# A change to a kernel

A Trainium2 kernel in raw Bass. Each change is traced through the code before it is run; then its result is given, and at the end why.

## The inputs

From the reference program:

~~~python
D_MODEL = 1024
BATCH = 1
SEQ = 256
DEPTH = 2
ATTN_HEAD_DIM = 64
ATTN_HEADS = D_MODEL // 256
ATTN_V_DIM = 2 * ATTN_HEAD_DIM
ATTN_QK_WIDTH = ATTN_HEADS * 2 * ATTN_HEAD_DIM
ATTN_V_WIDTH = ATTN_HEADS * ATTN_V_DIM
Q_BLOCK = 128
ROPE_THETA = 10000.0
SSM_GROUP_CH = 16
SSM_GROUPS = D_MODEL // 32
SSM_WIDTH = SSM_GROUPS * SSM_GROUP_CH
SSM_STATE = 64
SSM_DT_MIN = 1e-3
SSM_DT_MAX = 1e-1
N_BRANCHES = 2
OFF_K = ATTN_QK_WIDTH
OFF_V = OFF_K + ATTN_QK_WIDTH
OFF_U = OFF_V + ATTN_V_WIDTH
OFF_G = OFF_U + SSM_WIDTH
IN_WIDTH = OFF_G + N_BRANCHES * D_MODEL
D_FF = 256 * ((8 * D_MODEL // 3 + 255) // 256)
N_EXPERTS = 8
TOP_K = 2
MOE_BLOCK = 256
RMS_EPS = 1e-6
kernel_name = "hybrid_diffattn_s5_moe_encoder"
_drawn_inputs = setup_inputs
def setup_inputs(seed: int = 0) -> dict:
    key = jax.random.key(seed)
    ks = iter(jax.random.split(key, 40))
    f32 = jnp.float32
    n_dense = (DEPTH + 1) // 2
    n_moe = DEPTH // 2
    def nrm(shape, scale):
        return jax.random.normal(next(ks), shape, f32) * scale
    def gain(shape):
        return 1.0 + nrm(shape, 0.02)
    ssm_p = (DEPTH, 2, SSM_GROUPS, SSM_STATE)
    n_idx = jnp.arange(SSM_STATE, dtype=f32)
    return {
        "x": nrm((BATCH, SEQ, D_MODEL), 1.0),
        "norm_mix": gain((DEPTH, D_MODEL)),
        "w_in": nrm((DEPTH, D_MODEL, IN_WIDTH), D_MODEL ** -0.5),
        "attn_lambda": nrm((DEPTH, 4, ATTN_HEAD_DIM), 0.1),
        "attn_subln": gain((DEPTH, ATTN_V_DIM)),
        "ssm_lam_re": -0.5 + nrm(ssm_p, 0.01),
        "ssm_lam_im": math.pi * n_idx + nrm(ssm_p, 0.01),
        "ssm_log_dt": jax.random.uniform(next(ks), (DEPTH, 2, SSM_GROUPS), f32,
                                         math.log(SSM_DT_MIN), math.log(SSM_DT_MAX)),
        "ssm_b_re": nrm((DEPTH, 2, SSM_GROUPS, SSM_STATE, SSM_GROUP_CH), (2 * SSM_GROUP_CH) ** -0.5),
        "ssm_b_im": nrm((DEPTH, 2, SSM_GROUPS, SSM_STATE, SSM_GROUP_CH), (2 * SSM_GROUP_CH) ** -0.5),
        "ssm_c_re": nrm((DEPTH, 2, SSM_GROUPS, SSM_GROUP_CH, SSM_STATE), (2 * SSM_STATE) ** -0.5),
        "ssm_c_im": nrm((DEPTH, 2, SSM_GROUPS, SSM_GROUP_CH, SSM_STATE), (2 * SSM_STATE) ** -0.5),
        "ssm_d": nrm((DEPTH, SSM_WIDTH), 1.0),
        "w_glu": nrm((DEPTH, SSM_WIDTH, SSM_WIDTH), SSM_WIDTH ** -0.5),
        "w_branch": nrm((DEPTH, N_BRANCHES, ATTN_V_WIDTH, D_MODEL), ATTN_V_WIDTH ** -0.5),
        "w_out": nrm((DEPTH, D_MODEL, D_MODEL), D_MODEL ** -0.5),
        "norm_ffn": gain((DEPTH, D_MODEL)),
        "ffn_w1": nrm((n_dense, D_MODEL, D_FF), D_MODEL ** -0.5),
        "ffn_w3": nrm((n_dense, D_MODEL, D_FF), D_MODEL ** -0.5),
        "ffn_w2": nrm((n_dense, D_FF, D_MODEL), D_FF ** -0.5),
        "moe_router": nrm((n_moe, D_MODEL, N_EXPERTS), D_MODEL ** -0.5),
        "moe_w1": nrm((n_moe, N_EXPERTS, D_MODEL, D_FF), D_MODEL ** -0.5),
        "moe_w3": nrm((n_moe, N_EXPERTS, D_MODEL, D_FF), D_MODEL ** -0.5),
        "moe_w2": nrm((n_moe, N_EXPERTS, D_FF, D_MODEL), D_FF ** -0.5),
        "norm_final": gain((D_MODEL,)),
    }
def setup_inputs(seed=0):
    import zlib
    import numpy as np
    out = dict(_drawn_inputs(seed))
    spreads = {}
    factors = {}
    for name, (base, spread) in spreads.items():
        noise = np.random.default_rng([zlib.crc32(name.encode()), seed]).standard_normal(out[name].shape)
        drawn = base * np.exp(spread * noise) if base else spread * noise
        out[name] = __import__('jax').numpy.asarray(drawn.astype(out[name].dtype))
    for name, factor in factors.items():
        out[name] = (out[name] * factor).astype(out[name].dtype)
    return out
~~~

## The kernel

This version passes the check below. Parts that the changes do not touch are left out, as marked.

~~~python
import math
import concourse.bass as bass
from concourse import mybir
from contextlib import ExitStack
P = 128
SEQ, D = 256, 1024
TH = SEQ // P
KD = D // P
HEADS, HD = 4, 64
WA = HEADS * 2 * HD
NGATE = 2
IN_WIDTH = 4 * WA + NGATE * D
# ... lines 13 to 15 left out
PAIRS, GC, NS = 16, 16, 64
DUOS, CHUNKS = 8, 64
# ... lines 18 to 22 left out
MIX_TILES, FFN_TILES = 25, 3 * NCH
# ... lines 24 to 27 left out
C_ID, C_TRI, C_ONE, C_IOTA, C_SEL, C_COS, C_SIN = 0, 128, 256, 384, 513, 641, 705
# ... lines 29 to 31 left out
W_IN_COLUMN = {"q": 0, "k": 1, "v": 2, "u": 3, "g0": 4, "g1": 5, "g2": 6, "g3": 7}
W_IN_ORDER = (("u", "v", "q", "k", "g0", "g1", "g2", "g3"),) * 2
LOOP_PROJ = ((0, 1, 2, 3, 4, 5, 6, 7),) * 2
# ... lines 35 to 56 left out
def expert_order():
    steps = []
    for c in range(NEC):
        if c + 1 == NEC:
            steps.append([("w1a", c + 1), ("w1b", c + 1), ("w3a", c + 1), ("w2", c), ("w3b", c + 1)])
        elif c + 2 == NEC:
# ... lines 63 to 72 left out
        self.eng, self.sem, self.n, self.turn, self.per = eng, sem, 0, None, 0
# ... lines 74 to 78 left out
        self.turn, self.per, self.start = turn, per, self.n
# ... lines 80 to 84 left out
def build(nc, x, norm_mix, w_in, attn_lambda, attn_subln, ssm_lam_re, ssm_lam_im, ssm_log_dt, ssm_b_re, ssm_b_im,
# ... lines 86 to 91 left out
    with ctx:
        def sb(name, shape, dt=f32):
            return ctx.enter_context(nc.sbuf_tensor(name, shape, dt))
        def sem(name):
            return ctx.enter_context(nc.semaphore(name))
# ... lines 97 to 129 left out
        ident = cst[:, C_ID:C_ID + P]
        xn = qk[:, :, :, :].rearrange("p a t c -> p (a t c)").rearrange("p (t d) -> p t d", t=TH)
        gain = areg[:, :, :].rearrange("p t c -> p (t c)")
        gflat = gates[:, :, :, :].rearrange("p t g d -> p (t g d)")
# ... lines 134 to 143 stand in the diff
        wtab = [area(LOOP + 512 * i, 512).rearrange("p (r c) -> p r c", r=2) for i in range(2)]
        php = [area(LOOP + 1024, P), area(LOOP + 1024 + P, P), php_last[:, 0:P], php_last[:, P:2 * P]]
        decay = [area(LOOP + 1280 + 256 * i, 256).rearrange("p (j c) -> p j c", j=4) for i in range(2)]
        rot2 = area(LOOP + 1792, 512).rearrange("p (r c) -> p r c", r=2)
        zs = area(LOOP + 2304, 512).rearrange("p (r c) -> p r c", r=2)
        po1 = area(LOOP + 2816, 512).rearrange("p (r c) -> p r c", r=2)
        po2 = area(LOOP + 3328, 512).rearrange("p (r c) -> p r c", r=2)
        xst = [area(LOOP + 3840 + 520 * i, 520).rearrange("p (r e c) -> p r e c", r=2, e=2) for i in range(2)]
        def powers(ap):
            return ap.rearrange("p (r q d h) -> p r q d h", r=2, q=PAIRS, d=2)
        braw, bbar = powers(area(0, 1024)), powers(area(TMP + 2048, 1024))
# ... lines 155 to 162 stand in the diff
        coef = area(15616, 256).rearrange("p (k r c) -> p k r c", k=4, r=2)
# ... lines 164 to 172 stand in the diff
        PJ, PY, PV, TR = banks[0:2], banks[2:4], banks[4:6], banks[6:8]
        raw_full = [sem(f"raw_full{i}") for i in range(RAWS)]
        hi_ready, lo_ready, tile_used = sem("hi_ready"), sem("lo_ready"), sem("tile_used")
# ... lines 176 to 194 left out
        b_part, b_ready, c_ready = sem("b_part"), sem("b_ready"), sem("c_ready")
        kdiag_ready, kc_full, kc_ready, cbm_in = sem("kdiag_ready"), sem("kc_full"), sem("kc_ready"), sem("cbm_in")
        gelu_ready, chan_full = sem("gelu_ready"), sem("chan_full")
# ... lines 198 to 203 stand in the diff
                                                                     sem("gate_ready"), sem("m_ready"), sem("x_added"))
        qk_t_ready, u_ready, lam_ready, lam_exp = sem("qk_t_ready"), sem("u_ready"), sem("lam_ready"), sem("lam_exp")
        h_full, g_ready, h_done, ht_tr, ht_hi_ready, ht_lo_ready = (sem("h_full"), sem("g_ready"), sem("h_done"), sem("ht_tr"),
# ... lines 207 to 237 left out
        def moe_full_value(j, turn):
            s = moe_slot(j)
            base = raw_uses(s, T_MOE) if s < 3 else 0
            first = min(i for i in range(FFN_TILES) if moe_slot(i) == s)
            short = 16 * sum(1 for h in HALVED if raw_slot(h) == s) if s < 3 else 0
            return turn * (32 * FFN_TILES // RAWS) + (32 * (base + (j - first) // RAWS + 1) - short)
# ... lines 244 to 248 left out
        def row(i, n=1):
            return gflat[0:64, i * P:(i + n) * P]
        lamv = gflat[:, 4 * P:8 * P].rearrange("p (l a b c) -> p l a b c", l=2, a=2, b=2)
        lamp = gflat[:, 26 * P:28 * P].rearrange("p (j c) -> p j c", c=HD)
# ... lines 253 to 260 left out
        u_rows = ureg[:, :, :].rearrange("p t c -> p (t c)").rearrange("p (g t c) -> p g t c", g=2 * PAIRS, t=TH)
# ... lines 262 to 269 left out
        for name, n in TURN.items():
            if name != "par" and name[1:] in AT_ORDER:
                free_at[name] = (at_lo_ready, name[0] * AT_PER_LAYER + AT_ORDER[name[1:]] + 1)
            elif name[1] == "sc":
# ... lines 274 to 280 left out
        def wait_read(eng, name):
            s, v = free_at[name]
            eng.wait_ge(s, v)
# ... lines 284 to 288 left out
        def loop_tile(l):
            return T_MIX[l] + 16 - len(LOOP_PROJ[l])
        def loop_proj(l, s):
            k = LOOP_PROJ[l].index(s)
            return loop_tile(l) + k, 8 - len(LOOP_PROJ[l]) // 2 + k // 2, k % 2
# ... lines 294 to 297 left out
        def piece(start, size):
            return gflat[:, start:start + size]
        cols = piece(256, 48).rearrange("p (a t e) -> p a t e", a=2, t=2)
        zero_row = gflat[0:1, 1024:1024 + D]
# ... lines 302 to 331 left out
        KC_LOADS = 16 * 16
# ... lines 333 to 345 left out
        def product(tt, own, dst, src, j0, re, im, temps, conj):
            def num(i, q0, q1):
                n = par[:, i, j0 + 2 * q0:j0 + 2 * q1].rearrange("p (q d) -> p q d", d=2)
                return n.unsqueeze(3).broadcast_to([P, q1 - q0, 2, GC])
            def source(r, q0, q1):
                return next(aps[r][:, q0 - a:q1 - a] for a, b, aps in src if a <= q0 and q1 <= b)
            t1, t2 = temps
            for q0, q1, _ in dst:
                for r in range(2):
                    tt(t1[:, r, q0:q1], source(r, q0, q1), num(re, q0, q1), MUL)
                for r in range(2):
                    last = tt(t2[:, r, q0:q1], source(1 - r, q0, q1), num(im, q0, q1), MUL)
            own.step(last)
            for q0, q1, aps in dst:
                tt(aps[0], t1[:, 0, q0:q1], t2[:, 0, q0:q1], ADD if conj else SUB)
                last = tt(aps[1], t1[:, 1, q0:q1], t2[:, 1, q0:q1], SUB if conj else ADD)
            own.step(last)
        def phasors(eng, own, l, temps, squares, first, end):
# ... lines 364 to 378 left out
            if first == 1:
# ... lines 380 to 382 left out
            for power in range(first, end):
# ... lines 384 to 411 left out
        def _(sp):
            sp.dma_start(cst[:, C_ID:C_ID + P], consts[:, C_ID:C_ID + P]).then_inc(ident_in, 16)
            for j in range(2):
                sp.dma_start(xres[64 * j:64 * j + 64, :, :],
                             x[0, :, :].rearrange("(c j t) d -> j c t d", j=2, t=TH)[j, :, :, :]).then_inc(x_in, 16)
            def load(slot, parts):
                for dst, src in parts:
                    sp.dma_start(dst, src).then_inc(raw_full[slot], 16)
            def split_k(slot, w, k0, c0, n):
                kk = TW // n
                dst = raw[:, slot, :].rearrange("p (k c) -> p k c", c=n)
                src = w[k0 * P:(k0 + kk) * P, c0:c0 + n].rearrange("(k p) c -> p k c", p=P)
# ... lines 424 to 432 left out
            def static_tile(t, parts):
                slot = raw_slot(t)
                if t >= 3:
                    sp.wait_ge(lo_ready, t - 2)
                if t in HALVED:
                    (dst, src), rest = parts(slot)
                    sp.dma_start(dst, src).then_inc(half_in, 16)
# ... lines 440 to 442 left out
            def expert_tile(j, here, after):
# ... lines 444 to 452 left out
                elif kind[:2] == "w2":
                    load(s, split_k(s, m2, c * EC // P + (2 if kind == "w2b" else 0), 0, D))
                else:
# ... lines 456 to 466 stand in the diff
                for n in (W_IN_COLUMN[name] for name in W_IN_ORDER[l]):
                    for kh in range(2):
                        if t == loop_tile(l) + 3:
                            inner_moves(l)
                            sp.wait_ge(half_scores, 8 * l + 1)
                        static_tile(t, lambda s: split_k(s, w_in[l, :, :], 4 * kh, 512 * n, 512))
                        t += 1
                        if t == 2:
                            sp.dma_start(cst[:, C_TRI:C_END], consts[:, C_TRI:C_END]).then_inc(loads, 16)
                for b, n in ((None, 0), (0, 0), (0, 1), (1, 0), (1, 1)):
                    if l == 1 and (b, n) == (1, 1):
                        sp.wait_ge(chan_full, 2 * TH)
# ... lines 479 to 492 left out
            with sp.Fori(0, NCH - 1) as c:
                for i, (kind, ahead) in enumerate((("a", 1), ("b", 1), ("c", 0))):
                    slot = raw_slot(T_FFN0 + 2 + i)
                    sp.wait_ge(lo_ready, 3 * c + (T_FFN0 + 2 + i - 2))
                    if kind == "c":
                        dst = raw[:, slot, :].rearrange("p (f c) -> p f c", c=D)
                        for f in range(2):
                            sp.dma_start(dst[:, f, :], f2[bass.ds(c * FC + f * P, P), :]).then_inc(raw_full[slot], 16)
                    else:
                        k0 = 0 if kind == "a" else 4
                        dst = raw[:, slot, :].rearrange("p (k w c) -> p k w c", w=2, c=FC)
                        for j, w in enumerate((f1, f3)):
                            src = w[k0 * P:(k0 + 4) * P, bass.ds(c * FC + FC, FC)].rearrange("(k p) c -> p k c", p=P)
                            sp.dma_start(dst[:, :, j, :], src).then_inc(raw_full[slot], 16)
            static_tile(T_MIX1 - 1, lambda s: ffn_parts(s, "c", NCH - 1, f1, f3, f2))
            mixer(1)
            def expert(turn, here, after):
                for j in range(AHEAD, FFN_TILES + AHEAD):
# ... lines 511 to 515 left out
                    sp.wait_ge(lo_ready, turn * FFN_TILES + (T_MOE + j - RAWS + 1))
# ... lines 517 to 521 left out
            with sp.Fori(0, NE - 1) as e:
                expert(e, e, e + 1)
            sp.wait_ge(routed, 1)
            last = sp.value_load(table[0:1, 0:1], min_val=NE - 1, max_val=MAXB - 1)
            def expert_of(b):
                return sp.value_load(table[0:1, bass.ds(b - (NE - 2), 1)], min_val=0, max_val=NE - 1)
            with sp.If(last > NE - 1):
                with sp.Fori(NE - 1, last) as b:
                    expert(b, expert_of(b), expert_of(b + 1))
            expert(last, expert_of(last), None)
            for th in range(TH):
                sp.wait_ge(left_ready, th + 1)
                sp.wait_ge(final_ready, th + 1)
                for j in range(2):
                    sp.dma_start(out[0, :, :].rearrange("(c j t) d -> j t c d", j=2, t=TH)[j, th, :, :],
                                 xn[64 * j:64 * j + 64, th, :]).then_inc(stored, 16)
            sp.wait_ge(stored, 64)
        @block.tensor
        def _(pe):
            def mm(o, a, b, start, stop):
                return pe.matmul(o, a, b, start=start, stop=stop)
            def three(o, a_hi, a_lo, b_hi, b_lo, start, stop):
                mm(o, a_hi, b_hi, start, False)
                mm(o, a_hi, b_lo, False, False)
                return mm(o, a_lo, b_hi, False, stop)
# ... lines 547 to 551 left out
            def transposes(name, sources):
                bank = open_turn(name)
                for i, src in enumerate(sources):
                    rows = src.shape[0]
                    last = pe.transpose(bank[:, i * rows:(i + 1) * rows], src, ident[0:rows, 0:rows])
                last.then_inc(tr_full, 1)
            def proj(t, l, i, k0, first, last, between=None, rows=None, near_end=None):
                pe.wait_ge(lo_ready, t + 1)
                s = t % SPLITS
                for th in range(TH):
                    if rows is not None:
                        pe.wait_ge(at_lo_ready, at_count(l, rows[0], rows[1][th]))
                    if first and i == PJ_PER_LAYER - 1:
                        pe.wait_ge(x_added, 8 * l + th + 1)
                    elif first and i > 0:
                        pe.wait_ge(pj_free[th], pj_read(l, i - 1))
                    for k in range(4):
                        if near_end is not None and th == 1 and k == 3:
                            near_end()
                        m = three(PJ[th][:, :], at_hi[:, k0 + k, th * P:(th + 1) * P], at_lo[:, k0 + k, th * P:(th + 1) * P],
                                  hi[:, s, k * 512:(k + 1) * 512], lo[:, s, k * 512:(k + 1) * 512],
                                  first and k == 0, last and k == 3)
# ... lines 574 to 578 left out
            def first_proj():
                for half in range(2):
                    pe.wait_ge(half_lo if half == 0 else lo_ready, 1)
                    for th in range(TH):
                        if half == 0:
                            pe.wait_ge(at_lo_ready, at_count(0, "x", (0, 2)[th]))
                        elif th == 1:
# ... lines 586 to 597 left out
                    transposes((l, kind, 2 * th + n), [xn[:, th, (4 * n + i) * P:(4 * n + i + 1) * P] for i in range(4)])
            def merged_t(l, n):
                for th in range(TH):
                    pe.wait_ge(m_ready, 4 * l + 2 * n + th + 1)
# ... lines 602 to 625 stand in the diff
                    o = PY[q // 8][:, (q % 8) * 64:(q % 8) * 64 + 64]
                    for d in range(2):
                        for r in range(2):
# ... lines 629 to 639 stand in the diff
                    pe.wait_ge(loads, 16)
                pe.wait_ge(b_part, l + 1)
# ... lines 642 to 661 stand in the diff
                    m.then_inc(kc_full, 1)
            def channels(l):
                pe.wait_ge(gelu_ready, 2 * l + 2)
                for th in range(TH):
                    for j in range(2):
                        i = 2 * j + th
                        for q4 in range(4):
                            o = PV[th][32 * q4:32 * q4 + 32, :].rearrange("p (k j c) -> p k j c", k=4, j=2)
                            m = mm(o[:, :, j, :], cst[:, C_SEL + 32 * i:C_SEL + 32 * i + 32],
                                   s4.rearrange("p (k q c) -> p k q c", k=4, q=4)[:, :, q4, :], True, True)
                    m.then_inc(chan_full, 1)
            def states_numbers_t(l):
                pe.wait_ge(c_in, C_LOADS * (l + 1))
                for g in range(4):
                    bank = open_turn((l, "ct", g))
                    for i in range(4):
                        for odd in range(2):
                            m = mm(bank[64 * odd:64 * odd + 64, 64 * i:64 * i + 64], craw[g // 2][:, 4 * (g % 2) + i, :],
                                   ident.rearrange("p (j g h) -> p j g h", g=2, h=GC)[:, :, odd, :], True, True)
                    m.then_inc(tr_full, 1)
            def scores(l, j, c):
# ... lines 683 to 686 left out
                mm(bank[:, c * SEQ:(c + 1) * SEQ], q_t[c][:, h, th * P:(th + 1) * P],
                   k_t[:, h, :], True, True).then_inc(tr_full if c else half_scores, 1)
            def weights_t(l, j):
                pe.wait_ge(w_ready, 8 * l + j + 1)
                bank = open_turn((l, "o", j))
                for i in range(2):
                    m = pe.transpose(bank[:, i * P:(i + 1) * P], wdiff[:, i * P:(i + 1) * P], ident)
                m.then_inc(wt_tr, 1)
            def head_out(l, j):
                bank, h = TR[TURN[(l, "o", j)] % 2], j // 2
                pe.wait_ge(wt_ready, 8 * l + j + 1)
                for i in range(2):
                    m = mm(bank[:, 2 * P:3 * P], wdiff_t[:, i, :], vreg[:, i, h * P:(h + 1) * P], i == 0, i == 1)
                m.then_inc(tr_full, 1)
            def after_first(l):
                def work():
                    s5_out(l, 7)
# ... lines 704 to 706 left out
            def mixer(l):
# ... lines 708 to 711 left out
                else:
                    proj(t, l, 0, 0, True, False, lambda: norm_t(l, "x", 1), rows=("x", (0, 2)))
# ... lines 714 to 719 left out
                pe.wait_ge(pj_free[1], pj_read(l, 0))
                for g in range(2):
                    bank = open_turn((l, "u", g))
# ... lines 723 to 730 stand in the diff
                for i in range(2, 8 - len(LOOP_PROJ[l]) // 2):
                    proj(t + 2 * i, l, i, 0, True, False)
                    proj(t + 2 * i + 1, l, i, 4, False, True)
# ... lines 734 to 737 left out
                pe.wait_ge(rot_ready, 4 * l + 4)
                for th in range(TH):
                    transposes((l, "k", th), heads_of(qk[:, 1, :, :], th))
# ... lines 741 to 758 stand in the diff
                wait_read(pe, (l, "k", 1))
                wait_read(pe, (l, "q", 1))
# ... lines 761 to 783 stand in the diff
                    pe.wait_ge(a_ready, 2 * l + 2)
                    for th in range(TH):
                        transposes((l, "a", th), heads_of(areg, th))
# ... lines 787 to 791 left out
                proj(t + 16, l, 8, 4, True, True, rows=("sa", (0, 1)), near_end=attention_t)
# ... lines 793 to 812 left out
            for n in range(2):
                mm(PV[n][:, :], ident[0:32, 0:1].broadcast_to([32, P]), gain[0:32, n * 512:(n + 1) * 512],
# ... lines 815 to 843 left out
            def hidden_t2(done):
                pe.wait_ge(h_done, done)
                for th in range(TH):
                    for f in range(2):
                        m = pe.transpose(TR[0][:, f * SEQ + th * P:f * SEQ + (th + 1) * P],
                                         v_flat[:, (2 + th) * FC + f * P:(2 + th) * FC + (f + 1) * P], ident)
# ... lines 850 to 862 left out
            def last_down2(tile):
# ... lines 864 to 866 left out
                for n in range(2):
                    for th in range(TH):
# ... lines 869 to 874 left out
                        elif th == 0:
# ... lines 876 to 889 left out
            def keep_running(bank, n):
                for _ in range(n):
                    mm(bank[:, 0:448], ident, cst[:, C_TRI:C_TRI + 1].broadcast_to([P, 448]), True, True)
            def logits(half):
                for th in range(TH):
                    for k in range(4 * half, 4 * half + 4):
                        for i, a in enumerate((at_hi, at_lo)):
                            m = mm(PY[0][:, th * 16:(th + 1) * 16], a[:, k, th * P:(th + 1) * P], router_parts[:, k, :],
# ... lines 898 to 909 left out
            bank = PY[1]
            tri, ones = cst[:, C_TRI:C_TRI + P], cst[:, C_ONE:C_ONE + P]
            mm(bank[:, 0:8], tri, sel[:, 0, :], True, True)
            mm(bank[:, 8:16], tri, sel[:, 1, :], True, False)
            mm(bank[:, 8:16], ones, sel[:, 0, :], False, True)
            mm(bank[:, 16:24], ones, sel[:, 0, :], True, False)
            mm(bank[:, 16:24], ones, sel[:, 1, :], False, True).then_inc(pos_full, 1)
            def gather():
                for half in range(2):
                    for src, bank, signal in ((xn_hi, banks[4 + half], first_hi), (xn_lo, banks[6 + half], xe_full)):
                        for k in range(4):
                            c0 = (4 * half + k) * P
# ... lines 922 to 976 left out
            def last_combine(b):
                pe.wait_ge(gt_ready, b + 1)
                for n in range(2):
                    pe.wait_ge(tail_lo, n + 1)
                    for th in range(TH):
                        bank = comb_banks[2 * n + th]
                        mm(bank[:, :], gate_t[:, th, :], at_hi[:, 4 * n:4 * n + 4, P:2 * P], True, False)
                        mm(bank[:, :], gate_t[:, th, :], at_lo[:, 4 * n:4 * n + 4, P:2 * P], False, True).then_inc(tail_comb, 1)
# ... lines 985 to 1037 left out
        def _(act):
# ... lines 1039 to 1060 left out
            def at_part(l, kind, g, k0, kn, c0, scale=1.0):
                bank = wait_turn(act, (l, kind, g))
                act.activation(at_hi[:, k0:k0 + kn, c0:c0 + P], bank[:, 0:kn * P].rearrange("p (k c) -> p k c", k=kn),
                               ACT.Copy, scale=scale).then_inc(at_hi_ready, 1)
            def squares(n, added=None):
                for th in range(TH):
                    if added is not None:
                        act.wait_ge(x_added, added + th + 1)
                    half = slice(n * 512, (n + 1) * 512)
# ... lines 1070 to 1079 left out
            def evac(name, dst, bank_cols=512):
                bank = wait_turn(act, name)
                act.activation(dst, bank[:, 0:bank_cols], ACT.Copy).then_inc(tr_free[TURN[name] % 2], 1)
# ... lines 1083 to 1106 left out
            def head_back(l, j):
# ... lines 1108 to 1110 left out
                if j == 0:
                    act.wait_ge(cbm_in, KC_LOADS * (l + 1))
# ... lines 1113 to 1118 left out
            def state_numbers(l):
                for g in range(4):
                    bank = wait_turn(act, (l, "ct", g))
                    r, d = g // 2, g % 2
                    m = act.activation(cblk[:, r, :, 7 * d, :], bank[:, 0:256].rearrange("p (q h) -> p q h", h=GC),
                                       ACT.Copy, scale=1.0 if r == 0 else -1.0)
                    m.then_inc(tr_free[TURN[(l, "ct", g)] % 2], 1)
            def inner_copies(l):
                act.wait_ge(rot_ready, 4 * l + 4)
                for b, bank in enumerate(PY):
# ... lines 1129 to 1131 left out
            def scan_tables(l, m):
                n = DUOS * l + m
# ... lines 1134 to 1149 left out
            def mixer(l):
# ... lines 1151 to 1155 left out
                else:
# ... lines 1157 to 1167 left out
                    act.dma_start(gflat[:, 4 * P:8 * P], attn_lambda.rearrange("l a c -> (l a c)").partition_broadcast(P)).then_inc(lam_in, 16)
# ... lines 1169 to 1180 left out
                from_pj(l, 0, t + 1, lambda th: u_rows[:, :, th, :], ACT.Copy, inverse,
                        view=lambda b: b.rearrange("p (g c) -> p g c", g=2 * PAIRS))
                if l == 0:
# ... lines 1184 to 1186 left out
                    act.activation(par[:, :, :].rearrange("p i (l q d) -> p (i l) q d", l=2, q=PAIRS),
                                   bank[:, 0:448].rearrange("p (x d q) -> p x q d", d=2, q=PAIRS),
                                   ACT.Copy).then_inc(tr_free[TURN["par"] % 2], 1)
                    act.wait_ge(b_in, B_LOADS)
                    for r in range(2):
                        act.activation(PY[r][:, :], braw[:, r].rearrange("p q d h -> p (q d h)"), ACT.Copy).then_inc(braw_full, 1)
# ... lines 1193 to 1195 left out
                    from_pj(l, 1, t + 3, lambda th: vreg[:, th, :], ACT.Copy, inverse)
                    split_static(t + 5)
                else:
# ... lines 1199 to 1205 stand in the diff
                for i in range(t + 9, loop_tile(l) + 2):
                    split_static(i)
                for th in range(TH):
# ... lines 1209 to 1212 left out
                bflat = area(0, 4096)
                for g in B_TURNS:
                    evac((l, "b", g), bflat[:, g * 512:(g + 1) * 512])
# ... lines 1216 to 1220 left out
                for s in range(8):
                    if s < 7:
                        scan_tables(l, s + 1)
                    if s in LOOP_PROJ[l]:
# ... lines 1225 to 1229 left out
                    if s == 7:
                        act.wait_ge(y_done, DUOS * (l + 1))
                        for half in range(2):
                            act.activation(s4[:, 512 * half:512 * half + 512], PY[half][:, :], ACT.Gelu).then_inc(gelu_ready, 1)
# ... lines 1234 to 1236 left out
                    elif s in LOOP_PROJ[l] and loop_proj(l, s)[2] == 1:
# ... lines 1238 to 1318 left out
            def ffn_turn(c, used, first=False):
# ... lines 1320 to 1322 left out
                if not first:
# ... lines 1324 to 1328 left out
            act.activation(root_mark, ident[:, 0:1], ACT.Silu)
# ... lines 1330 to 1432 left out
        def _(dve):
# ... lines 1434 to 1450 left out
            def at_part(l, kind, g, k0, kn, c0, scale=None):
# ... lines 1452 to 1454 left out
                dst, first = at_lo[:, k0:k0 + kn, c0:c0 + P], at_hi[:, k0:k0 + kn, c0:c0 + P].bitcast(f32)
                if scale is None:
                    tt(dst, src, first, SUB).then_inc(at_lo_ready, 1)
                else:
                    stt(dst, src, scale, first, MUL, SUB).then_inc(at_lo_ready, 1)
# ... lines 1460 to 1503 left out
            def rotated(l, m):
# ... lines 1505 to 1507 left out
                dve.wait_ge(pv_full, n + 1)
# ... lines 1509 to 1549 left out
            def inner_diagonal(l):
# ... lines 1551 to 1553 left out
                tt(kdiag, cst[:, C_UNIT:C_UNIT + GC].unsqueeze(1).broadcast_to([P, PAIRS, GC]),
                   dskip[:, l, :].unsqueeze(2).broadcast_to([P, PAIRS, GC]), MUL).then_inc(kdiag_ready, 1)
# ... lines 1556 to 1779 left out
            def hidden_lo(n, cols, dst=ht_lo[:, :, :], first=ht_hi[:, :, :]):
                dve.wait_ge(ht_hi_ready, n)
                tt(dst[:, :, 0:cols], TR[0][:, 0:2 * cols].rearrange("p (f s) -> p f s", f=2),
                   first[:, :, 0:cols].bitcast(f32), SUB).then_inc(ht_lo_ready, 1)
# ... lines 1784 to 1826 left out
            pos = bank[:, 0:16].rearrange("p (t e) -> p t e", t=2)
# ... lines 1828 to 1952 left out
        def _(pool):
# ... lines 1954 to 1991 left out
            def turn_forward(l, m):
# ... lines 1993 to 2006 left out
                if n >= 2:
                    pool.wait_ge(y_done, n - 1)
# ... lines 2009 to 2028 left out
            for l in range(2):
                if l == 1:
                    pool.wait_ge(y_done, DUOS)
# ... lines 2032 to 2068 left out
            def after(i):
                tt(small[:, 82 + i:83 + i], ident[:, 0:1], ident[:, 0:1], MUL).then_inc(pool_passed, 1)
# ... lines 2071 to 2097 left out
def shape_constants():
# ... lines 2099 to 2114 left out
    half = HD // 2
    freq = (1.0 / (np.float32(10000.0) ** (np.arange(half, dtype=np.float32) / np.float32(half)))).astype(np.float32)
    pos = (4 * (np.arange(P)[:, None] % 64) + 2 * (np.arange(P)[:, None] // 64) + np.arange(TH)).astype(np.float32)
# ... lines 2118 to 2136 left out
~~~

## The check

Each version is built for the chip and then run in the instruction-level simulator with its race detector on. The run must end, and the outputs must be finite and agree with the reference within bounds. A version can fail by a data race, a semaphore race, a deadlock, NaN or inf, wrong values, a read of memory that it has not written, or a refusal by the build. The simulator fills memory that was never written with NaN and refuses most reads of bytes that still belong to an earlier tile. The race detector takes semaphore waits and drains, with what follows from them, as order. Queue order serves between TensorE's matmuls and transposes, except in the row-tile case below; on another engine it does not order a compute instruction's write after an earlier compute instruction's read, whatever the distance. It also counts as data races, when nothing orders them, two engines on one PSUM bank and 32-partition quadrant, reads included; two matmuls from different row tiles of one tiling mode into one bank and quadrant; and two Pool instructions in which different Q7 cores both read or both write the same 16 partitions, the cores being counted from each operand's start partition. A wait on an engine's compute instruction covers its earlier compute instructions. Most reads of SBUF or PSUM bytes last written under another tensor's name are refused, padding included.

## Change 1, to the kernel above

~~~diff
--- before.py
+++ after.py
@@ -134,10 +134,10 @@
         ssm = raw[:, 3:RAWS, :].rearrange("p s w -> p (s w)")
         def area(start, size):
             return ssm[:, start:start + size]
-        bbt = area(0, 4096).rearrange("p (q d r s) -> p q d r s", q=PAIRS, d=2, r=2)
+        bbt = area(0, 4096).rearrange("p (m d r g s) -> p m d r g s", m=DUOS, d=2, r=2, g=2)
         cblk = area(4096, 4096).rearrange("p (r q i h) -> p r q i h", r=2, q=PAIRS, i=8)
-        ut4 = area(8192, 1024).rearrange("p (q c) -> p q c", q=PAIRS)
-        cbm = area(9216, 1024).rearrange("p (q c) -> p q c", q=PAIRS)
+        ut4 = area(8192, 1024).rearrange("p (m g c) -> p m g c", m=DUOS, g=2)
+        cbm = area(9216, 1024).rearrange("p (m g c) -> p m g c", m=DUOS, g=2)
         w1t = area(10240, 1024).rearrange("p (r j c) -> p r j c", r=2, c=16)
         w16t = area(11264, 128).rearrange("p (r j c) -> p r j c", r=2, c=2)
         TMP, LOOP = 11520, 11392
@@ -155,8 +155,8 @@
         bt = [powers(area(1024 + 1024 * i, 1024)) for i in range(2)]
         pt = [powers(area(c0, 1024)) for c0 in (14592, TMP)]
         craw = [area(c0, 512).rearrange("p (i s) -> p i s", i=8) for c0 in (8192, TMP + 1024)]
-        bpre = gflat.rearrange("p (r x) -> p r x", r=2)[:, :, 512:2048].rearrange("p r (q i h) -> p r q i h", q=12, i=8)
-        bpre_end = [area(c0, 512).rearrange("p (q i h) -> p q i h", q=4, i=8) for c0 in (15872, 12672)]
+        bpre = [a.rearrange("p (a h) -> p a h", h=GC) for a in (gflat[:, 0:2048], gflat[:, 2048:4096])]
+        bpre_end = [area(c0 - 96, 608).rearrange("p (a h) -> p a h", h=GC) for c0 in (15872, 12672)]
         kc = gain[:, 0:896].rearrange("p (q c) -> p q c", q=8)
         kdiag = area(LOOP + 1792, 256).rearrange("p (q h) -> p q h", q=PAIRS)
         s4 = area(1024, 1024)
@@ -164,9 +164,16 @@
         coef_tmp = [area(2048 + 64 * i, 64).rearrange("p (r c) -> p r c", r=2) for i in range(2)]
         def whole(ap):
             return [(0, PAIRS, [ap[:, r] for r in range(2)])]
+        def power_places(a, pairs, k):
+            first, step, skip = a.shape[1] - 8 * pairs + 4 - k, 4 * pairs + 2 * k - 5, max(0, 3 * k - 6)
+            v = a[:, first - skip:first - skip + 2 * step, :].rearrange("p (d z) h -> p d z h", d=2)
+            return v[:, :, skip:skip + 4 * pairs - 3:4, :].rearrange("p d q h -> p q d h")
         def b_power(k):
-            pos = slice(4 - k, 4 + k, 2 * k - 1)
-            return [(0, 12, [bpre[:, r, :, pos, :] for r in range(2)]), (12, PAIRS, [bpre_end[r][:, :, pos, :] for r in range(2)])]
+            return [(0, 12, [power_places(a, 12, k) for a in bpre]), (12, PAIRS, [power_places(a, 4, k) for a in bpre_end])]
+        def power_pair(m, d, r):
+            a, pairs, m0 = (bpre[r], 12, m) if m < 6 else (bpre_end[r], 4, m - 6)
+            first = a.shape[1] - 8 * pairs + 4 * pairs * d + 8 * m0
+            return a[:, first:first + 8, :].rearrange("p a h -> p (a h)")
         def c_power(k):
             return whole(cblk[:, :, :, k:8 - k:7 - 2 * k, :])
         banks = [ctx.enter_context(nc.psum_tensor(f"bank{i}", [P, 512], f32)) for i in range(8)]
@@ -198,6 +205,7 @@
         pv_full, php_ready, wtab_half, wtab_ready, decay_ready = (sem("pv_full"), sem("php_ready"), sem("wtab_half"), sem("wtab_ready"),
                                                                   sem("decay_ready"))
         zs_ready, zs_used, states_ready, y_done = sem("zs_ready"), sem("zs_used"), sem("states_ready"), sem("y_done")
+        pv_straight, y_straight, y_across = sem("pv_straight"), sem("y_straight"), sem("y_across")
         max_ready, exp_ready, w_ready, wt_tr, wt_ready = sem("max_ready"), sem("exp_ready"), sem("w_ready"), sem("wt_tr"), sem("wt_ready")
         o_ready, avar_ready, aroot_ready, a_ready = sem("o_ready"), sem("avar_ready"), sem("aroot_ready"), sem("a_ready")
         s_ready, tg_ready, s2_ready, gate_ready, m_ready, x_added = (sem("s_ready"), sem("tg_ready"), sem("s2_ready"),
@@ -456,11 +464,11 @@
                     load(s, split_k(s, m1 if kind[:2] == "w1" else m3, 0 if kind[2] == "a" else KD // 2, c * EC, EC))
             def inner_moves(l):
                 sp.wait_ge(kc_ready, 2 * (l + 1))
-                for half in range(2):
+                for e in range(2):
                     for g in range(2):
                         for i in range(4):
-                            r0, s0 = 64 * g + GC * i, 64 * g + 32 * half
-                            sp.dma_start(cbm[r0:r0 + GC, 8 * half:8 * half + 8, :],
+                            r0, s0 = 64 * e + GC * i, 64 * g + 32 * e
+                            sp.dma_start(cbm[r0:r0 + GC, :, g, :],
                                          kc[s0:s0 + GC, :, GC * (3 - i):GC * (3 - i) + 64]).then_inc(cbm_in, 16)
             def mixer(l):
                 t = T_MIX[l]
@@ -602,24 +610,43 @@
                     transposes((l, "m", 2 * th + n), [gates[:, th, 0, (4 * n + i) * P:(4 * n + i + 1) * P] for i in range(4)])
             def heads_of(region, th):
                 return [region[:, th, h * P:(h + 1) * P] for h in range(HEADS)]
-            def s5_in(l, m):
+            def s5_in(l, m, across):
                 n = DUOS * l + m
-                if n >= 2:
+                if across:
+                    pe.wait_ge(pv_straight, n + 1)
+                elif n >= 2:
                     pe.wait_ge(zs_ready, n - 1)
                 v = PV[m % 2][:, :].rearrange("p (r e d c) -> p r e d c", r=2, e=2, d=2)
-                for e in range(2):
-                    for d in range(2):
-                        for r in range(2):
-                            for g in range(2):
-                                rows = slice(64 * g, 64 * g + 64)
-                                rhs = ut4[rows, 2 * m + e, :] if d == 0 else ut4[rows, 2 * m + e, ::-1]
-                                last = mm(v[rows, r, e, d, :], bbt[rows, 2 * m + e, d, r, :], rhs, True, True)
-                last.then_inc(pv_full, 1)
+                for d in range(2):
+                    for r in range(2):
+                        for e in range(2):
+                            g = 1 - e if across else e
+                            rows = slice(64 * e, 64 * e + 64)
+                            rhs = ut4[rows, m, g, :] if d == 0 else ut4[rows, m, g, ::-1]
+                            last = mm(v[64 * g:64 * g + 64, r, e, d, :], bbt[rows, m, d, r, g, :], rhs, True, True)
+                last.then_inc(pv_full if across else pv_straight, 1)
+            def y_inner(l, ms, across):
+                first = DUOS * l + ms[0]
+                if across:
+                    pe.wait_ge(y_straight, first + len(ms))
+                    if ms[0] > 0:
+                        pe.wait_ge(y_done, first)
+                elif ms[0] == 0:
+                    pe.wait_ge(cbm_in, KC_LOADS * (l + 1))
+                else:
+                    pe.wait_ge(y_across, first)
+                for m in ms:
+                    for e in range(2):
+                        g = 1 - e if across else e
+                        q, rows = 2 * m + e, slice(64 * e, 64 * e + 64)
+                        o = PY[q // 8][64 * g:64 * g + 64, (q % 8) * 64:(q % 8) * 64 + 64]
+                        last = pe.matmul(o, cbm[rows, m, g, :], ut4[rows, m, g, :], start=m % 4 == 0 and not across, stop=False,
+                                         skip_group_check=True)
+                    last.then_inc(y_across if across else y_straight, 1)
             def s5_out(l, m):
                 n = DUOS * l + m
                 pe.wait_ge(states_ready, n + 1)
-                if m == 0:
-                    pe.wait_ge(cbm_in, KC_LOADS * (l + 1))
+                pe.wait_ge(y_across, DUOS * l + {0: 2, 6: DUOS}.get(m, m + 1))
                 xs = xst[m % 2]
                 for e in range(2):
                     q = 2 * m + e
@@ -629,11 +656,8 @@
                             for g in range(2):
                                 rows = slice(64 * g, 64 * g + 64)
                                 states = xs[rows, r, e, 0:64] if d == 0 else xs[rows, r, e, 65:129][:, ::-1]
-                                mm(o[rows, :], cblk[rows, r, q, 4 * d:4 * d + 4, :].rearrange("p i h -> p (i h)"), states,
-                                   d + r == 0, False)
-                    for g in range(2):
-                        rows = slice(64 * g, 64 * g + 64)
-                        last = mm(o[rows, :], cbm[rows, q, :], ut4[rows, q, :], False, True)
+                                last = pe.matmul(o[rows, :], cblk[rows, r, q, 4 * d:4 * d + 4, :].rearrange("p i h -> p (i h)"),
+                                                 states, start=False, stop=m % 4 == 3 and e == 1 and d + r == 2, skip_group_check=True)
                 last.then_inc(y_done, 1)
             def inner(l):
                 if l == 0:
@@ -642,20 +666,19 @@
                 pe.wait_ge(kdiag_ready, l + 1)
                 pe.wait_ge(c_ready, l + 1)
                 for b, bank in enumerate(PY):
-                    for half in range(2):
+                    for e in range(2):
                         for g in range(2):
                             k = slice(64 * g, 64 * g + GC)
-                            o = bank[64 * g + 32 * half:64 * g + 32 * half + GC, 0:448].rearrange("p (q c) -> p q c", q=4)
-                            q0 = 8 * half + 4 * b
-                            pe.matmul(o[:, :, 3 * GC:4 * GC], ident[k, k], kdiag[k, q0:q0 + 4, :], start=True, stop=False,
+                            o = bank[64 * g + 32 * e:64 * g + 32 * e + GC, 0:448].rearrange("p (q c) -> p q c", q=4)
+                            pe.matmul(o[:, :, 3 * GC:4 * GC], ident[k, k], kdiag[k, 8 * b + e:8 * b + 8:2, :], start=True, stop=False,
                                       skip_group_check=True)
                     for i in range(4):
                         for d in range(2):
                             c0 = 112 * i + (0 if d else 3 * GC)
                             for r in range(2):
-                                for half in range(2):
+                                for e in range(2):
                                     for g in range(2):
-                                        q, rows, r0 = 8 * half + 4 * b + i, slice(64 * g, 64 * g + 64), 64 * g + 32 * half
+                                        q, rows, r0 = 2 * (4 * b + i) + e, slice(64 * g, 64 * g + 64), 64 * g + 32 * e
                                         m = pe.matmul(bank[r0:r0 + GC, c0:c0 + 64], bbar[rows, r, q, d, :],
                                                       cblk[rows, r, q, 4 * d:4 * d + 4, :].rearrange("p i h -> p (i h)"),
                                                       start=False, stop=i == 3 and d == 1 and r == 1, skip_group_check=True)
@@ -723,8 +746,9 @@
                     for q in range(8):
                         for g2 in range(2):
                             for j in range(2):
-                                r0, rows = 64 * g2 + 32 * j, slice(64 * j, 64 * j + 64)
-                                m = mm(bank[r0:r0 + 32, 64 * q:64 * q + 64],
+                                r0, rows = 64 * (q % 2) + 32 * j, slice(64 * j, 64 * j + 64)
+                                c0 = 64 * (2 * (q // 2) + g2)
+                                m = mm(bank[r0:r0 + 32, c0:c0 + 64],
                                        u_rows[rows, 2 * (8 * g + q) + g2, :, :].rearrange("p t c -> p (t c)"),
                                        ident[rows, rows], True, True)
                     m.then_inc(tr_full, 1)
@@ -741,18 +765,21 @@
                 pe.wait_ge(b_ready, l + 1)
                 for g in B_TURNS:
                     bank = open_turn((l, "b", g))
-                    for i in range(8):
-                        q, d, r = 2 * g + i // 4, i // 2 % 2, i % 2
-                        for g2 in range(2):
-                            rows = slice(64 * g2, 64 * g2 + 64)
-                            src = bpre[rows, r, q, 4 * d:4 * d + 4, :] if q < 12 else bpre_end[r][rows, q - 12, 4 * d:4 * d + 4, :]
-                            m = mm(bank[rows, 64 * i:64 * i + 64], src.rearrange("p i h -> p (i h)"), ident[rows, rows], True, True)
+                    for i in range(4):
+                        d, r = i // 2, i % 2
+                        m = pe.transpose(bank[:, i * P:(i + 1) * P], power_pair(g, d, r), ident)
                     m.then_inc(tr_full, 1)
                     if g == 1:
                         wait_read(pe, (l, "u", 0))
                         wait_read(pe, (l, "u", 1))
                         wait_read(pe, (l, "b", 0))
-                        s5_in(l, 0)
+                        s5_in(l, 0, False)
+                    if g == 2:
+                        s5_in(l, 0, True)
+                        wait_read(pe, (l, "b", 1))
+                        s5_in(l, 1, False)
+                    if g == 3:
+                        s5_in(l, 1, True)
                 wait_read(pe, (l, "b", B_TURNS[-2]))
                 wait_read(pe, (l, "b", B_TURNS[-1]))
                 wait_read(pe, (l, "k", 0))
@@ -761,23 +788,29 @@
                 for s in range(8):
                     scores(l, s, 0)
                     scores(l, s, 1)
-                    if s == 0:
-                        s5_in(l, 1)
                     if s > 0:
                         weights_t(l, s - 1)
                     if s in LOOP_PROJ[l]:
                         tile, i, half = loop_proj(l, s)
                         proj(tile, l, i, 4 * half, half == 0, half == 1, after_first(l) if s == 7 else None)
-                    elif s < 7:
-                        s5_out(l, s)
                     if s == 0:
                         pe.wait_ge(pj_free[1], pj_read(l, place_of(l, "v")))
                     if 0 < s < 7:
                         head_out(l, s - 1)
-                    if s < 7 and s in LOOP_PROJ[l]:
+                    if s < 7:
+                        inners = {0: (0, 1), 5: (6, 7), 6: ()}.get(s, (s + 1,))
+                        if s > 0 and s < 6:
+                            s5_in(l, s + 2, False)
+                        if inners:
+                            y_inner(l, inners, False)
+                        if s == 0:
+                            s5_in(l, 2, False)
+                            y_inner(l, inners, True)
                         s5_out(l, s)
                         if s < 6:
-                            s5_in(l, s + 2)
+                            s5_in(l, s + 2, True)
+                        if s > 0 and inners:
+                            y_inner(l, inners, True)
                 channels(l)
                 head_out(l, 7)
                 def attention_t():
@@ -1199,7 +1232,7 @@
                     split_static(t + 5)
                     from_pj(l, 1, t + 3, lambda th: vreg[:, th, :], ACT.Copy, inverse)
                 for g in range(2):
-                    evac((l, "u", g), ut4[:, 8 * g:8 * g + 8, :].rearrange("p q c -> p (q c)"))
+                    evac((l, "u", g), ut4[:, 4 * g:4 * g + 4, :, :].rearrange("p m g c -> p (m g c)"))
                 split_static(t + 6)
                 split_static(t + 7)
                 split_static(t + 8)
~~~

### Trace

1. Hunks in order.
 - Views: `bbt` becomes (m d r g s); `ut4` and `cbm` become (m g c); same areas.
 - `bpre` and `bpre_end` become flat lists of 16-wide places. `power_places`, `b_power` and `power_pair` index them.
 - New semaphores `pv_straight`, `y_straight`, `y_across`.
 - `inner_moves`: the halves of `kc` and `cbm` follow e.
 - `s5_in` is split into straight and across (PV banks). New `y_inner` (PY banks). `s5_out` loses its cbm matmuls and gains a `y_across` wait.
 - `inner`: q becomes 2(4b+i)+e.
 - u turns: new rows and columns. b turns: four full transposes. `s5_in(l, 0)` and `s5_in(l, 1)` are issued inside the b loop.
 - The s loop is reordered; the ACT evacuation of u changes view.

2. Sizes. `bbt` has 8·2·2·2·64 = 4096 columns; `ut4` and `cbm` have 8·2·64 = 1024. `bpre` entries have 2048/16 = 128 places. `bpre_end` entries have 608/16 = 38 places, starting 96 columns before c0.

3. Do the power places leave their array or overwrite neighbours? With B = A − 8·pairs, `power_pair` reads B + 4·pairs·d + 8·m0 onward, so place (q,d,i) is B + 4·pairs·d + 4q + i. The old positions 4−k and 3+k mean i = 4−k for d=0 and i = k−1 for d=1. `first` = B+4−k, and adding `step` = 4·pairs+2k−5 gives B+4·pairs+k−1, which matches.
 - The split needs skip+4·pairs−3 ≤ step, so skip ≤ 2k−2: k=1..4 gives 0≤0, 0≤2, 3≤4, 6≤6.
 - End of the slice for A=128: 125, 128, 128, 128. For A=38: 35, 38, 38, 38. Lowest start for A=38 is 6−6 = 0.
 - The strided slice has ceil((4·pairs−3)/4) = pairs entries, and the shape is [P, pairs, 2, 16] as `product` expects.
 - Bytes touched are columns 512:2048 and 2560:4096 of `gflat`, and c0:c0+512 in the ends: the old footprint. The extra 96 columns are never accessed.

4. Is every place read by the transposes written? Powers 1 to 4 fill i = 3,2,1,0 for d=0 and 0..3 for d=1, so all eight places of each pair are filled. The transpose puts input column 64e+16i+h on that partition and input partition 64g+s at column 128(2d+r)+64g+s. The unchanged copy `bflat[:, g * 512:(g + 1) * 512]` then makes exactly `bbt[64e.., m, d, r, g, s]`. A 128×128 fp32 transpose into 128 columns of one bank is legal, and four fill it.

5. u turns. For q, partitions are 64(q%2)+32j and columns 64(2(q//2)+g2). So e is the partition half, and m,g are the columns: q=0,g2=1 goes to column 64, and q=7,g2=1 to rows 64.. at column 448. The evacuation into `ut4[:, 4 * g:4 * g + 4, :, :]` is 512 flat columns in the same order. Row tile j lands only in quadrant 2e+j, so each quadrant sees one row tile.

6. Inner kernel. `kdiag[k, 8 * b + e:8 * b + 8:2, :]` selects q = 8b+e, +2, +4, +6, equal to 2(4b+i)+e. The later matmuls use the same q at column 112i, rows 64g+32e; quadrant 2g+e sees row tile g only. The `kc` block index becomes m = 4b+i, assuming the unseen copy puts bank b into blocks 4b.., as the old q0 implied. `inner_moves` takes rows 64g+32e to `cbm[64e+16i.., :, g, :]`: [16,8,64] both sides, 2·2·4 = 16 DMAs, and `KC_LOADS = 16 * 16` agrees.

7. `s5_in`. Operands `bbt[64e..,m,d,r,g]` and `ut4[64e..,m,g]` give `v[64g.., r, e, d]`, the old result for q=2m+e. Do two row tiles meet? Straight sends row tile 0 to quadrants 0,1 and row tile 1 to 2,3; across swaps them. The PSUM page of the Trainium skill says that two TensorE writes from different row tiles of one tiling mode into one bank and quadrant raise an error, so queue order does not serve. Across waits `pe.wait_ge(pv_straight, n + 1)`, incremented by the last straight matmul of n, which covers the earlier ones. The next straight in that bank (n+2) waits zs_ready n+1, meaning the work on n, which `rotated` begins with `dve.wait_ge(pv_full, n + 1)`. The first two uses have no earlier across in those banks, and for l=1, n=8 waits 7 and n=9 waits 8.

8. Early `s5_in(l, 1)`. It reads m=1 of `bbt` after `wait_read(pe, (l, "b", 1))` and `ut4` after both u waits. This needs turn 1 to precede turn 2 in `B_TURNS`, whose definition is left out; the existing wait for turn 0 at g==1 fits ascending order. m = 2..7 come after the waits on the last two b turns, as before.

9. `y_inner` accumulation. Straight m=0, start=True: e=0 clears quadrants 0,1 and writes q=0; e=1 clears quadrants 2,3 and writes q=1 at column 64. Across m=0 has start=False onto clear bits, so it overwrites q=0 in 2,3 and q=1 in 0,1. m=1..3 likewise. m=4 repeats the clear in PY[1], before any other write there. Could a later first flag erase partial sums? `s5_out` is now `start=False` throughout, and no other start reaches PY during the loop. Thus states add where bits are set. Stop is on m=3 and m=7 with the group check skipped, like `inner`.

10. PY row-tile order. `s5_out` maps row tile g to half g, like straight; only across is crossed. Values relative to 8l:
 - s=0: straight 0,1; across waits y_straight 2; `s5_out(0)` waits y_across 2.
 - s=1: straight 2 waits y_across 2; `s5_out(1)` waits 2; across 2 waits y_straight 3 and y_done 2, both met by issued work.
 - s=3: straight 4 waits 4; `s5_out(3)` waits 4; across 4 waits y_done 4.
 - s=5: straight 6,7 wait 6; `s5_out(5)` waits 6; across waits y_straight 8 and y_done 6.
 - s=6: `s5_out(6)` waits 8 (the dictionary entry `DUOS`). s=7: `s5_out(7)` waits 8.
 Every crossed pair is ordered by a completion, and every value is reached by earlier instructions.

11. Removed cbm wait. `s5_out` at m=0 lost `cbm_in`, while `y_inner` waits it for `ms[0] == 0` before the first cbm read and before PY is overwritten, so ACT's reads of the inner kernel are over (`kc_ready` precedes the DMAs). Layer 1 takes `KC_LOADS * 2`.

12. Deadlock. Straight m=s+2 waits for zs of m=s before `s5_out(s)`. That output already needs states of m=s, downstream of zs, and pv_full for m=s was raised by across at s−2 or in the b loop. So no new dependency on later PE work appears. `y_done` still counts one per m, and its final value follows all reads of `ut4` and `cbm`, so the Gelu into `s4` (inside `bbt`) stays behind them.

13. Weighing. Layout, flags and counts agree through every consumer printed. The riskiest new access is the across matmul into PY beside `s5_out` and straight; `pe.wait_ge(y_across, DUOS * l + {0: 2, 6: DUOS}.get(m, m + 1))` with the waits in `y_inner` closes it. What remains open includes the unseen `B_TURNS` order and any unseen use of `bpre`. The forecast is a pass.

Verdict before the run: it passes the check (chance of passing: 86 in 100).

### Result

The version passed the check.

## Why change 1 passed

A near version failed with a data race:

~~~text
PsumBankConflict: PSUM bank conflict (core 0): PE WRITE(bank4) and the earlier PE WRITE(bank4) both use PSUM bank 4, partitions 64-95, and nothing orders them: the earlier instruction is PE instruction #488 and engine PE is only synchronized with PE instructions through #477. PSUM collision: two Tensor Engine matmuls from different row tiles (stationary operands at SBUF partitions 64 and 0, tiling mode 64x64) write the same PSUM bank quadrant (partitions 64-127 and 64-127) without ordering. The PE array runs different row tiles of one tiling mode concurrently; on trn2 this is NRT error 1004 (PSUM_COLLISION) at 4 or more fp32 columns per matmul and silently wrong sums at 1-2 columns.
[cut]
~~~

From that version to this one (the hunks that bear on the fault; one other is left out):

~~~diff
--- before.py
+++ after.py
@@ -206,4 +206,5 @@
                                                                   sem("decay_ready"))
         zs_ready, zs_used, states_ready, y_done = sem("zs_ready"), sem("zs_used"), sem("states_ready"), sem("y_done")
+        pv_straight, y_straight, y_across = sem("pv_straight"), sem("y_straight"), sem("y_across")
         max_ready, exp_ready, w_ready, wt_tr, wt_ready = sem("max_ready"), sem("exp_ready"), sem("w_ready"), sem("wt_tr"), sem("wt_ready")
         o_ready, avar_ready, aroot_ready, a_ready = sem("o_ready"), sem("avar_ready"), sem("aroot_ready"), sem("a_ready")
@@ -610,23 +611,41 @@
             def heads_of(region, th):
                 return [region[:, th, h * P:(h + 1) * P] for h in range(HEADS)]
-            def s5_in(l, m):
+            def s5_in(l, m, across):
                 n = DUOS * l + m
-                if n >= 2:
+                if across:
+                    pe.wait_ge(pv_straight, n + 1)
+                elif n >= 2:
                     pe.wait_ge(zs_ready, n - 1)
                 v = PV[m % 2][:, :].rearrange("p (r e d c) -> p r e d c", r=2, e=2, d=2)
-                for cross in range(2):
-                    for d in range(2):
-                        for r in range(2):
-                            for e in ((1, 0), (0, 1))[cross]:
-                                g = 1 - e if cross else e
-                                rows = slice(64 * e, 64 * e + 64)
-                                rhs = ut4[rows, m, g, :] if d == 0 else ut4[rows, m, g, ::-1]
-                                last = mm(v[64 * g:64 * g + 64, r, e, d, :], bbt[rows, m, d, r, g, :], rhs, True, True)
-                last.then_inc(pv_full, 1)
+                for d in range(2):
+                    for r in range(2):
+                        for e in range(2):
+                            g = 1 - e if across else e
+                            rows = slice(64 * e, 64 * e + 64)
+                            rhs = ut4[rows, m, g, :] if d == 0 else ut4[rows, m, g, ::-1]
+                            last = mm(v[64 * g:64 * g + 64, r, e, d, :], bbt[rows, m, d, r, g, :], rhs, True, True)
+                last.then_inc(pv_full if across else pv_straight, 1)
+            def y_inner(l, ms, across):
+                first = DUOS * l + ms[0]
+                if across:
+                    pe.wait_ge(y_straight, first + len(ms))
+                    if ms[0] > 0:
+                        pe.wait_ge(y_done, first)
+                elif ms[0] == 0:
+                    pe.wait_ge(cbm_in, KC_LOADS * (l + 1))
+                else:
+                    pe.wait_ge(y_across, first)
+                for m in ms:
+                    for e in range(2):
+                        g = 1 - e if across else e
+                        q, rows = 2 * m + e, slice(64 * e, 64 * e + 64)
+                        o = PY[q // 8][64 * g:64 * g + 64, (q % 8) * 64:(q % 8) * 64 + 64]
+                        last = pe.matmul(o, cbm[rows, m, g, :], ut4[rows, m, g, :], start=m % 4 == 0 and not across, stop=False,
+                                         skip_group_check=True)
+                    last.then_inc(y_across if across else y_straight, 1)
             def s5_out(l, m):
                 n = DUOS * l + m
                 pe.wait_ge(states_ready, n + 1)
-                if m == 0:
-                    pe.wait_ge(cbm_in, KC_LOADS * (l + 1))
+                pe.wait_ge(y_across, DUOS * l + {0: 2, 6: DUOS}.get(m, m + 1))
                 xs = xst[m % 2]
                 for e in range(2):
@@ -638,9 +657,6 @@
                                 rows = slice(64 * g, 64 * g + 64)
                                 states = xs[rows, r, e, 0:64] if d == 0 else xs[rows, r, e, 65:129][:, ::-1]
-                                mm(o[rows, :], cblk[rows, r, q, 4 * d:4 * d + 4, :].rearrange("p i h -> p (i h)"), states,
-                                   d + r == 0, False)
-                    for g in range(2):
-                        rows = slice(64 * e, 64 * e + 64)
-                        last = mm(o[64 * g:64 * g + 64, :], cbm[rows, m, g, :], ut4[rows, m, g, :], False, True)
+                                last = pe.matmul(o[rows, :], cblk[rows, r, q, 4 * d:4 * d + 4, :].rearrange("p i h -> p (i h)"),
+                                                 states, start=False, stop=m % 4 == 3 and e == 1 and d + r == 2, skip_group_check=True)
                 last.then_inc(y_done, 1)
             def inner(l):
@@ -758,5 +774,11 @@
                         wait_read(pe, (l, "u", 1))
                         wait_read(pe, (l, "b", 0))
-                        s5_in(l, 0)
+                        s5_in(l, 0, False)
+                    if g == 2:
+                        s5_in(l, 0, True)
+                        wait_read(pe, (l, "b", 1))
+                        s5_in(l, 1, False)
+                    if g == 3:
+                        s5_in(l, 1, True)
                 wait_read(pe, (l, "b", B_TURNS[-2]))
                 wait_read(pe, (l, "b", B_TURNS[-1]))
@@ -774,14 +794,22 @@
                         tile, i, half = loop_proj(l, s)
                         proj(tile, l, i, 4 * half, half == 0, half == 1, after_first(l) if s == 7 else None)
-                    elif s < 7:
-                        s5_out(l, s)
                     if s == 0:
                         pe.wait_ge(pj_free[1], pj_read(l, place_of(l, "v")))
                     if 0 < s < 7:
                         head_out(l, s - 1)
-                    if s < 7 and s in LOOP_PROJ[l]:
+                    if s < 7:
+                        inners = {0: (0, 1), 5: (6, 7), 6: ()}.get(s, (s + 1,))
+                        if s > 0 and s < 6:
+                            s5_in(l, s + 2, False)
+                        if inners:
+                            y_inner(l, inners, False)
+                        if s == 0:
+                            s5_in(l, 2, False)
+                            y_inner(l, inners, True)
                         s5_out(l, s)
                         if s < 6:
-                            s5_in(l, s + 2)
+                            s5_in(l, s + 2, True)
+                        if s > 0 and inners:
+                            y_inner(l, inners, True)
                 channels(l)
                 head_out(l, 7)
~~~

The risk is the cross matmuls, those with g = 1 - e. With the pair index split into m and e, e picks the stationary row half and g the output half, so g = 1 - e sends row tile 0 to partitions 64–127 and row tile 1 to 0–63.

The rule is on the PSUM skill page and in the message: row tiles of one tiling mode run concurrently, so two of them writing one bank and quadrant need a completion between them; TensorE queue order is not enough.

The near version issued both kinds in one `s5_in`, `for cross in range(2):`, with no wait between. The message names bank4, which is `PV[0]`, partitions 64–127, operands at 64 and 0. Likely the pair is a straight e=1, g=1 write and the first cross one, e=0, g=1; the message gives only #488.

Here `pe.wait_ge(pv_straight, n + 1)` stands before the across half, and the straight half's last matmul increments `pv_straight`. The next straight use of the bank waits on `zs_ready`, which likely follows `pv_full`.

The near `s5_out` wrote `cbm[rows, m, g, :]` crosswise into PY with no wait either. The message as printed, which is cut, does not report that; it names only bank4. Now `y_inner` and the `y_across` and `y_done` waits order straight, across and state writes. Before the change each row half in `s5_in` and `s5_out` wrote only its own output half.

The trace in hindsight. The forecast was right. Step 7 decided it, with step 10 doing the same for PY; the near run's bank4 conflict is the clash that step 7 asked about. Recounted: slice ends 125 and 128 or 35 and 38, 16 DMAs of 16 giving 256, `y_across` targets 2, 2, 4, 6, 8, 8 at s = 0, 1, 3, 5, 6, 7 all agree.

Steps resting on left-out lines include 6 (the `kc` copy), 7 (the end of `rotated` to `zs_ready`), 8 (`B_TURNS` order) and 11 (who raises `kc_ready`). The pass shows that none of these broke the simulated run; the chip was not run.

To carry over. When a TensorE change makes a row half of the stationary operand write the other output half, list which row tile writes each bank and quadrant, and require a semaphore wait or an explicit drain wherever the row tile changes within one tiling mode, since queue order does not cover it.
